# A change to a kernel

A Trainium2 kernel in raw Bass. Each change is traced through the code before it is run; then its result is given, and at the end why.

## The inputs

From the reference program:

~~~python
D_MODEL = 1024
BATCH = 1
SEQ = 256
DEPTH = 2
N_EVEN = (DEPTH + 1) // 2
N_ODD = DEPTH // 2
NORM_EPS = 1e-6
SSD_HEAD_DIM = 64
SSD_HEADS = 16
SSD_GROUPS = 2
SSD_HEADS_PER_GROUP = SSD_HEADS // SSD_GROUPS
SSD_STATE = 128
SSD_CHUNK = 128
CONV_WIDTH = 4
D_SSM = SSD_HEADS * SSD_HEAD_DIM
CONV_DIM = D_SSM + 2 * SSD_GROUPS * SSD_STATE
GLA_HEADS = 4
GLA_KEY_DIM = D_MODEL // 2
GLA_VAL_DIM = D_MODEL
GLA_HEAD_K = GLA_KEY_DIM // GLA_HEADS
GLA_HEAD_V = GLA_VAL_DIM // GLA_HEADS
GLA_GATE_RANK = 16
GLA_GATE_NORM = 16.0
GLA_CHUNK = 64
IN_SIZES = (D_SSM, CONV_DIM, SSD_HEADS, GLA_KEY_DIM, GLA_KEY_DIM, GLA_VAL_DIM, GLA_VAL_DIM, GLA_GATE_RANK)
IN_COLS = sum(IN_SIZES)
MIX_WIDTH = D_SSM + GLA_VAL_DIM
MLA_HEADS = 16
MLA_NOPE = 64
MLA_ROPE = 32
MLA_V = 64
MLA_Q_RANK = 384
MLA_KV_RANK = 256
ROPE_THETA = 10000.0
ATTN_BLOCK = 128
FFN_HIDDEN = -(-(8 * D_MODEL) // (3 * 256)) * 256
N_RET_HEADS = 4
RET_HEAD_DIM = 128
RET_WIDTH = N_RET_HEADS * RET_HEAD_DIM
def setup_inputs(seed=0):
    out = dict(first_inputs(seed))
    for name, value in second_inputs(seed + 1).items():
        if name != "x":
            out[name + "_2"] = value
    return out
def setup_inputs(seed=0):
    import zlib
    import numpy as np
    out = dict(_drawn_inputs(seed))
    spreads = {}
    factors = {'ssd_norm': 3.811,
     'gla_gk_b': 2.731,
     'gla_norm': 6.016,
     'mix_norm_odd': 8.0,
     'q_lora_norm': 8.0,
     'kv_lora_norm': 8.0,
     'q_nope_norm': 8.0,
     'q_rope_norm': 8.0,
     'k_nope_norm': 8.0,
     'k_rope_norm': 8.0,
     'ffn_norm': 2.72,
     'ret_norm_g_2': 31.237,
     'pool_scale_2': 22.693,
     'conv_b_pw1_2': 31.591,
     'conv_b_dw_2': 46.308,
     'conv_ln_g_2': 108.736,
     'conv_ln_b_2': 200.0,
     'conv_b_pw2_2': 200.0,
     'mixer_norm_g_2': 2.877,
     'ffn_norm_g_2': 8.0}
    for name, (base, spread) in spreads.items():
        noise = np.random.default_rng([zlib.crc32(name.encode()), seed]).standard_normal(out[name].shape)
        drawn = base * np.exp(spread * noise) if base else spread * noise
        out[name] = jnp.asarray(drawn.astype(out[name].dtype))
    for name, factor in factors.items():
        out[name] = (out[name] * factor).astype(out[name].dtype)
    return out
~~~

## The kernel

This version passes the check below. Parts that the changes do not touch are left out, as marked.

~~~python
from contextlib import ExitStack
import numpy as np
import concourse.bass as bass
from concourse import mybir
F32 = mybir.dt.float32
F32R = mybir.dt.float32r
I32 = mybir.dt.int32
U32 = mybir.dt.uint32
ALU = mybir.AluOpType
ACT = mybir.ActivationFunctionType
AX = mybir.AxisListType.X
P = 128
# ... lines 13 to 99 left out
    def at(self, name):
        return self.value.get(name, (None, 0))
# ... lines 102 to 112 left out
        self.turn = 0
        self.tenant = {}
        self.kept = set()
        self.spots = spots
    def take(self, name, bank=None, keep=False):
# ... lines 118 to 122 left out
        gone = self.tenant.get(bank)
        self.tenant[bank] = name + ".gone"
        self.spots[name] = bank
# ... lines 126 to 130 left out
        self.arena, self.at = arena, 0
# ... lines 132 to 142 left out
def f32(ap):
    return ap.bitcast(F32)
# ... lines 145 to 153 left out
        self.S = room(1536, 2, 3)
# ... lines 155 to 186 left out
        self.PT = [room(512) for _ in range(2)]
# ... lines 188 to 240 left out
MLA_BLOCKS = [("q", 0, 16, 32, 64), ("q", 0, 8, 64, 0), ("q", 8, 8, 64, 0), ("k", 0, 8, 64, 0), ("k", 8, 8, 64, 0),
              ("v", 0, 8, 64, 0), ("v", 8, 8, 64, 0)]
MLA_ROUNDS = [x for h in range(0, 16, 4) for x in ((0, h, 4), (1, h, 2), (1, h + 2, 2))]
# ... lines 244 to 246 left out
def build(nc, d_x, d_ws, d_cols, d_c0, d_c1, d_c2, d_gkw2, d_poolw, d_rows, d_pos, d_diag, d_out):
    ctx = ExitStack()
    with ctx:
# ... lines 250 to 254 left out
        both = sb("both", [P, SLOTS, 512], F32R)
        ahi, alo = both[:, :, 0:256], both[:, :, 256:512]
# ... lines 257 to 273 left out
        sig, at, last = tally.sig, tally.at, tally.last
        spots = {}
# ... lines 276 to 287 left out
        def col(name, i=0, n=1, parts=P):
            if name == "gains":
                return raw[:, 0, 256 + i:257 + i]
            a = COLS[name][0] + i
            return cols[0:parts, a:a + n]
        def width(n):
            return PLAN[abs(n)][2] * PLAN[abs(n)][4]
        def bank(name):
            return banks[spots.get(name, 0)]
# ... lines 297 to 313 left out
        def sp_program(e):
# ... lines 315 to 323 left out
            for p, n in enumerate(ORDER[3:], 3):
# ... lines 325 to 347 left out
                if old == 0:
                    e.wait_ge(*at("xlo0.7"))
# ... lines 350 to 360 left out
        def pe_program(e):
            ring = Ring(spots)
            def claim(name, b=None, keep=False):
                b, gone = ring.take(name, b, keep)
                if gone:
                    e.wait_ge(*at(gone))
                return banks[b]
# ... lines 368 to 382 left out
            def stationary(key, n, b, done):
                wh, wl = weights(n)
                for i in range(2):
                    for k in range(8):
                        if n == 1 and i == 0 and k in (2, 4, 6):
                            e.wait_ge(*at({2: "lo1.c", 4: "lo1.b", 6: "lo1.d"}[k]))
                        m = mm3(b[:, 256 * i:256 * i + 256], wh[:, k, 128 * i:128 * i + 128],
                                wl[:, k, 128 * i:128 * i + 128], ahi[:, k, :], alo[:, k, :], k == 0, k == 7)
                m.then_inc(*sig(key, done, f"done{n}"))
            def paired(key, n, names, spot, done, mid=None):
                wh, wl = weights(n)
                for i in range(2):
# ... lines 395 to 397 left out
                    for k in range(8):
# ... lines 399 to 401 left out
                        m = e.matmul(b[:, 256:512], wl[:, k, fs], ahi[:, k, :], start=False, stop=k == 7,
                                     skip_group_check=True)
                    m.then_inc(*sig(key, f"{done}.{i}", *([f"done{n}"] if i else [])))
            def moving(key, n, bs, ncols, k0, done=None, first=None, mid=None, at_k=2):
                wh, wl = weights(n)
                kk = PLAN[n][2]
                for k in range(kk):
# ... lines 409 to 412 left out
                    for t in range(2):
                        m = mm3(bs[t][:, 0:ncols], ahi[:, k0 + k, 128 * t:128 * t + 128],
                                alo[:, k0 + k, 128 * t:128 * t + 128], wh[:, k, :], wl[:, k, :],
# ... lines 416 to 419 left out
            def rows_out(key, s, n, bs, slots, ready, first, final, mid=None):
                wh, wl = weights(n)
                for i, (t, c) in enumerate(((0, 0), (1, 0), (0, 1), (1, 1)) if mid else ((0, 0), (0, 1), (1, 0), (1, 1))):
                    if mid and i == 3:
                        mid()
                    for k, slot in enumerate(slots):
                        if i == 0:
                            e.wait_ge(*at(ready[k]))
                        m = mm3(bs[2 * t + c][:, :], ahi[:, slot, 128 * t:128 * t + 128],
                                alo[:, slot, 128 * t:128 * t + 128], wh[:, k, half(c)], wl[:, k, half(c)],
# ... lines 430 to 432 left out
                m.then_inc(*sig(key, f"done{n}", f"sum{s}.11"))
            def turn_half(key, s, c):
                for t in range(2):
# ... lines 436 to 442 stand in the diff
                    if j % 2:
                        m.then_inc(*sig(key, f"xT{s}.{j // 2}"))
            def opened(key, n, names, done, s):
                wh, wl = weights(n)
                for k0 in (0, 4):
                    for i in range(2):
# ... lines 449 to 451 left out
                        for k in range(k0, k0 + 4):
# ... lines 453 to 457 left out
                            m = e.matmul(b[:, 256:512], wl[:, k, fs], ahi[:, k, :], start=False, stop=k == 7,
# ... lines 459 to 471 left out
            def ssd_stage():
# ... lines 473 to 477 left out
                bs = [claim(f"xT0.{i}") for i in range(4)]
                for t in range(2):
                    for j in range(8):
                        if j in (0, 3):
                            e.wait_ge(*at(f"xn{t}{j // 3}"))
                        o = 256 * (j % 2) + 128 * t
                        m = tr(bs[j // 2][:, o:o + 128], T.zs[:, t, 128 * j:128 * j + 128])
                        if t and j % 2:
# ... lines 486 to 492 stand in the diff
                def turn_xs(t, c):
                    b = claim(f"xs{t}{c}")
                    e.wait_ge(*at("conv2"))
# ... lines 496 to 512 left out
                def outputs(n):
# ... lines 514 to 537 left out
                    ring.kept.discard(spots[f"Y{c}{g}"])
# ... lines 539 to 565 left out
                def head(h, spot=None):
                    vs = slice(256 * h, 256 * h + 256)
                    s_ = T.S[:, h % 2]
                    b = claim(f"o{h}", spot)
                    e.wait_ge(*at(f"S{h}"))
# ... lines 571 to 618 left out
                def turn(j):
# ... lines 620 to 623 left out
                for c in range(4):
# ... lines 625 to 637 left out
                    else:
                        head(3, 5)
                        turn(0)
# ... lines 641 to 653 left out
                turn(1)
                bs = open_out(0)
                ring.over = (0, 1, 2, 3)
                for j in range(8):
# ... lines 658 to 660 left out
                    if j < 6:
                        turn(j + 2)
# ... lines 663 to 684 left out
            def mla_stage():
                key, T = "pe.mla", mla
                ring.over, ring.turn = tuple(range(8)), 6
# ... lines 688 to 695 left out
                def project(bi):
                    kind, h0, nh, d, o0 = MLA_BLOCKS[bi]
# ... lines 698 to 701 left out
                    for t in range(2):
                        b = claim(f"pj{bi}.{t}")
                        for k in range(kk):
# ... lines 705 to 707 left out
                            m = mm3(b[:, :], ahi[:, slot, 128 * t:128 * t + 128], alo[:, slot, 128 * t:128 * t + 128],
                                    wh[:, k, cc:cc + 512], wl[:, k, cc:cc + 512], k == 0, k == kk - 1)
                        fin = t == 1 and (kind == "q" or bi in (4, 6))
# ... lines 711 to 717 stand in the diff
                            for t in range(2):
                                m = tr(b[0:96, 256 * i + 128 * t:256 * i + 128 * t + 128], src[:, t, 2 * hp + i, :])
                        m.then_inc(*sig(key, f"{name}T{hp}"))
# ... lines 721 to 727 stand in the diff
                        m = e.matmul(b[:, nk * h:nk * h + nk], T.qT[0:96, h0 + h, 128 * t:128 * t + 128],
                                     T.kT[0:96, h0 + h, 0:nk], start=True, stop=True)
                    m.then_inc(*sig(key, f"Sm{i}"))
                def turn_p(i):
# ... lines 732 to 735 left out
                    m.then_inc(*sig(key, f"PT{i}"))
                def mix(i):
                    t, h0, nh = MLA_ROUNDS[i]
                    j = i // 3
                    if i % 3 == 0:
                        claim(f"mix{j}", (4, 5, 0, None)[j], keep=True)
                    ob = bank(f"mix{j}")
# ... lines 743 to 749 stand in the diff
                            m = e.matmul(ob[:, 64 * hh:64 * hh + 64], T.PT[i % 2][:, pp:pp + 128],
                                         T.v[:, kt, 64 * (h0 + h):64 * (h0 + h) + 64], start=kt == 0, stop=kt == t)
                    m.then_inc(*sig(key, f"mixm{i}"))
                    if i % 3 == 1 and j:
                        ring.kept.discard(spots[f"mix{j - 1}"])
                    if i == 11:
                        ring.kept.discard(spots["mix3"])
                def turn(j):
                    turn_slots(key, f"at{j}", lambda t, i: T.o[:, t, 128 * (2 * j + i):128 * (2 * j + i) + 128], 2,
                               f"att{j}")
                def out(j, mid=None):
                    rows_out(key, 2, CHUNK["w_o", j], bs, OUT_SLOTS[j], (f"alo{j}.0", f"alo{j}.1"), j == 0, j == 3, mid)
# ... lines 762 to 765 left out
                for hp in range(3):
                    turn_heads(hp)
                for i in range(12):
                    if i == 11:
                        ring.over = (0, 1, 2, 3)
# ... lines 771 to 776 stand in the diff
                        turn_p(i - 2)
                    if 3 <= i < 11:
                        mix(i - 3)
                    if i in (8, 10):
                        turn(i // 2 - 4)
# ... lines 782 to 787 left out
                out(1, lambda: turn(2))
                mix(10)
                mix(11)
                out(2, lambda: turn(3))
                out(3, lambda: turn_half("pe.ffn1", 3, 0))
            def ret_stage():
                key, T = "pe.ret", ret
                ring.over, ring.turn = tuple(range(8)), 6
                def turn_qk(name, src):
                    for hp in range(2):
                        b = claim(f"r{name}t{hp}")
                        e.wait_ge(*at(f"r{name}1"))
                        for i in range(2):
                            for t in range(2):
                                h = 2 * hp + i
                                m = tr(b[:, 256 * i + 128 * t:256 * i + 128 * t + 128],
                                       src[:, t, 128 * h:128 * h + 128])
                        m.then_inc(*sig(key, f"r{name}T{hp}"))
# ... lines 806 to 883 left out
            def conf_stage():
# ... lines 885 to 911 left out
                def turn(t, c, spot):
# ... lines 913 to 960 left out
                for ft in (5, 6, 7):
                    ring.take(f"acc{ft}", 5 + ft % 3)
# ... lines 963 to 967 left out
                taps(7, "tp7.1", 4, slice(128, 256), 10, lambda: turn(0, 0, 3))
                turn(0, 1, 2)
# ... lines 970 to 972 left out
                out_part(0, 1, b0, lambda: turn(1, 0, 1))
                turn(1, 1, 0)
# ... lines 975 to 988 left out
        def act_program(e):
            def hi(n):
# ... lines 991 to 995 left out
                e.activation(split_parts(n)[0], raw_part(n), ACT.Copy).then_inc(*sig("act.hi", f"hi{n}"))
            def run(key, name, out, a, func, **kw):
                e.activation(out, a, func, **kw).then_inc(*sig(key, *([name] if name else [])))
            def own():
                e.wait_ge(*last("act"))
            def squares(key, s, t, c, spot):
                e.wait_ge(*at(xname(s, t, c)))
                i = 2 * t + c
                run(key, f"sq{s}.{t}{c}", banks[spot][:, :], xt[:, t, half(c)], ACT.Square, scale=1.0 / 32.0,
# ... lines 1005 to 1007 left out
            def fill_x(key, s, gname, g0, part=range(4)):
                for i in part:
                    e.wait_ge(*at(f"xT{s}.{i}"))
                    for j in range(2):
                        k = 2 * i + j
                        run(key, f"xhi{s}.{k}", ahi[:, k, :], bank(f"xT{s}.{i}")[:, 256 * j:256 * j + 256], ACT.Copy,
                            scale=col(gname, g0 + k))
            def opening(key, s, gname, g0, n):
                squares(key, s, 0, 0, 4)
                squares(key, s, 1, 0, 6)
                fill_x(key, s, gname, g0, (0, 1))
                hi(n)
                squares(key, s, 0, 1, 5)
                fill_x(key, s, gname, g0, (2, 3))
                squares(key, s, 1, 1, 7)
            def fill(key, turned, slots, names, gains, free=None):
# ... lines 1024 to 1026 left out
                for j, slot in enumerate(slots):
                    kw = {} if gains[j] is None else {"scale": gains[j]}
                    run(key, names[j], ahi[:, slot, :], bank(turned)[:, 256 * j:256 * j + 256], ACT.Copy, **kw)
            def ssd_stage():
                key, T = "act.ssd", ssd
                e.dma_start(ident, d_c0[:, 0:128]).then_inc(*sig("act.ident", "in.ident", by=16))
                for t in range(2):
                    squares(key, 0, t, 0, 2 * t)
                for t in range(2):
# ... lines 1036 to 1042 stand in the diff
                hi(2)
                def exps(n):
                    e.wait_ge(*at(f"d{n}"))
                    run(key, f"e{n}", T.M[:, n % 3, :], T.M[:, n % 3, :], ACT.Exp)
                def pv_copy(g):
                    e.wait_ge(*at(f"pvm{g}"))
                    run(key, f"pv{g}", T.pv[:, g, :], bank(f"pv{g}")[:, :], ACT.Copy)
# ... lines 1050 to 1058 left out
                for j in range(6):
# ... lines 1060 to 1064 left out
                    run(key, None, T.xbc[:, 2 * j:2 * j + 2, 3:259], cut(b[:, :], 2), ACT.Copy)
                    for i in range(2):
                        ft = 2 * j + i
                        run(key, f"acc{ft}", T.acc[:, ft, :], b[:, 256 * i:256 * i + 256], ACT.Identity,
                            scale=col("conv_w", 36 + ft), bias=col("conv_b", ft))
                    tally.value[f"cv{j}.gone"] = at(f"acc{2 * j + 1}")
                    if j == 1:
                        e.wait_ge(*at("nabs"))
                        run(key, "u", T.u, T.nabs, ACT.Exp)
                        run(key, "ea", T.ea[:, 0:16], col("a_log", 0, 16), ACT.Exp)
                    if j == 2:
# ... lines 1076 to 1078 left out
                        for h in range(4):
                            run(key, f"X{h}", T.X[:, 256 * h:256 * h + 256],
                                bank(f"gk{h // 2}")[:, 256 * (h % 2):256 * (h % 2) + 256], ACT.Identity,
                                bias=col("gk_b", h))
# ... lines 1083 to 1091 left out
                for i, dst in enumerate((T.k, T.k, T.q, T.q)):
                    hi(9 + i)
                    e.wait_ge(*at(f"kq{i}"))
                    run(key, f"kq{i}.gone", dst[:, half(i % 2)], bank(f"kq{i}")[:, :], ACT.Copy)
# ... lines 1096 to 1100 left out
                    else:
                        for c in range(2):
                            e.wait_ge(*at(f"xsT{i - 2}{c}"))
                            run(key, f"xs{i - 2}{c}.gone", T.xs[:, i - 2, half(c)], bank(f"xs{i - 2}{c}")[:, :],
                                ACT.Copy)
                    if i == 3:
                        e.wait_ge(*at("btT"))
                        run(key, "bt", T.bt[:, :, :], cut(bank("bt")[:, 0:256], 2), ACT.Copy)
                        tally.value["bt.gone"] = at("bt")
                for c in range(2):
                    hi(13 + 2 * c)
                    if c == 0:
                        e.wait_ge(*at("cum"))
                        run(key, "g1", T.U, T.X, ACT.Exp, scale=1.0 / 16)
                    else:
                        exps(1)
                        e.wait_ge(*at("Uend"))
                        run(key, "g3", T.U, T.U, ACT.Exp, scale=1.0 / 16)
                        run(key, "g2", T.X, T.X, ACT.Exp, scale=-1.0 / 16)
# ... lines 1120 to 1127 left out
                def turn(j):
                    slots = [(8 + 2 * j) % 12, (9 + 2 * j) % 12]
                    gains = [col("gla_norm", i) if j < 4 else col("ssd_norm", 2 * (j - 4) + i) for i in range(2)]
# ... lines 1131 to 1172 left out
            def ffn_stage(f):
# ... lines 1174 to 1179 left out
                for j in range(12):
                    if j < 11:
# ... lines 1182 to 1201 left out
                        for i in range(2):
                            run(key, f"f{f}.hhi{j}.{i}", ahi[:, 8 + (2 * j + i) % 4, :],
                                ffn.hh[:, j % 2, 256 * i:256 * i + 256], ACT.Copy)
# ... lines 1205 to 1214 left out
            def mla_stage():
# ... lines 1216 to 1222 left out
                for t in range(2):
                    e.wait_ge(*at(f"r2.{t}"))
                    run(key, f"dq0.{t}.gone", T.cq[:, t, 0:384], bank(f"dq0.{t}")[:, 0:384], ACT.Copy,
                        scale=st[:, 4 + t:5 + t])
                fill(key, "cqT.0", [8, 9], ["cqhi0", "cqhi1"], [col("q_lora", 0), col("q_lora", 1)])
                fill(key, "cqT.1", [10], ["cqhi2"], [col("q_lora", 2)])
# ... lines 1229 to 1232 left out
                for t in range(2):
                    run(key, f"dq1.{t}.gone", T.cq[:, t, 384:672], bank(f"dq1.{t}")[:, 0:288], ACT.Copy,
                        scale=st[:, 4 + t:5 + t])
# ... lines 1236 to 1240 left out
                def values(bi):
                    for t in range(2):
                        e.wait_ge(*at(f"pjm{bi}.{t}"))
                        run(key, f"pj{bi}.{t}.gone", T.v[:, t, 512 * bi - 2560:512 * bi - 2048], bank(f"pj{bi}.{t}")[:, :],
                            ACT.Copy, scale=st[:, 10 + t:11 + t])
                    tally.value[f"mla.v{bi - 5}"] = at(f"pj{bi}.1.gone")
                for bi in range(5):
                    for t in range(2):
# ... lines 1249 to 1257 left out
                        run(key, f"hsq{i}", T.sqb[t], bank(f"pj{bi}.{t}")[:, :], ACT.Square, scale=st[:, a:a + 1])
                        if 0 < i < 9:
                            root(key, i - 1)
                    if bi == 0:
                        fill(key, "kvT.0", [11, 0], ["kvhi0", "kvhi1"], [col("kv_lora", 0), col("kv_lora", 1)])
                run(key, None, T.stats[:, 127:128], eps, ACT.Exp)
                def turn_heads(hp):
                    e.wait_ge(*at(f"qT{hp}"))
                    run(key, f"qh{hp}", T.qT[0:96, 2 * hp:2 * hp + 2, :], cut(bank(f"qt{hp}")[0:96, :], 2), ACT.Copy,
                        scale=col("qfull", 0, 1, 96))
                    tally.value[f"qt{hp}.gone"] = at(f"qh{hp}")
                def attend(i):
                    t, h0, nh = MLA_ROUNDS[i]
                    nk = 128 * (t + 1)
                    S = T.Sb[i % 3]
                    e.wait_ge(*at(f"m{i}"))
                    for h in range(nh):
                        c = 16 * t + h0 + h
# ... lines 1276 to 1286 stand in the diff
                    turn_heads(hp)
                hi(CHUNK["w_o", 0])
                def turn(j):
                    fill(key, f"at{j}.0", OUT_SLOTS[j], [f"ahi{j}.0", f"ahi{j}.1"], [None, None])
                for i in range(12):
# ... lines 1292 to 1300 left out
                    if i in (8, 10):
                        turn(i // 2 - 4)
# ... lines 1303 to 1307 left out
                turn(2)
                hi(CHUNK["w_o", 3] + 1)
                turn(3)
            def root(key, i):
                bi, (kind, h0, nh, d, o0) = i // 2, MLA_BLOCKS[i // 2]
                a = 16 * i if i < 2 else 32 + 8 * (i - 2)
                e.wait_ge(*at(f"red{i}"))
                run(key, f"root{i}", mla.stats[:, a:a + nh], mla.stats[:, a:a + nh], ACT.Sqrt, scale=1.0 / d, bias=eps)
            def ret_stage():
                key, T = "act.ret", ret
                opening(key, 4, "mixer_norm_g", 0, CHUNK["ret_w_in", 1])
                for i, dst in enumerate((T.q, T.k, T.v, T.u, T.g)):
# ... lines 1320 to 1325 left out
                    if i == 3:
                        for hp in range(2):
                            e.wait_ge(*at(f"rkT{hp}"))
                            run(key, f"rkh{hp}", T.kT[:, 2 * hp:2 * hp + 2, :], cut(bank(f"rkt{hp}")[:, :], 2), ACT.Copy)
                            tally.value[f"rkt{hp}.gone"] = at(f"rkh{hp}")
                    if i:
                        hi(n + 3)
                    if i == 4:
                        tally.value["ru"] = at("rp3.1.gone")
                        for j in range(2):
                            e.wait_ge(*at(f"pom{j}"))
                            run(key, f"yT{j}", T.yT[:, 2 * j:2 * j + 2, :], cut(bank(f"po{j}")[:, :], 2), ACT.Copy)
                            tally.value[f"po{j}.gone"] = at(f"yT{j}")
                        for j in range(2):
                            fill(key, f"pw.{j}", [8 + 2 * j, 9 + 2 * j], [f"phi{2 * j}", f"phi{2 * j + 1}"],
                                 [col("pool_scale", 2 * j), col("pool_scale", 2 * j + 1)])
                    e.wait_ge(*at(f"rpm{i}"))
                    for t in range(2):
                        if i == 0:
                            e.wait_ge(*at(f"r4.{t}"))
                        run(key, f"rp{i}.{t}.gone", dst[:, t, :], bank(f"rp{i}.{t}")[:, :],
                            ACT.Silu if i == 4 else ACT.Copy, scale=st[:, 4 + t:5 + t])
# ... lines 1348 to 1350 left out
                    if i == 2:
                        for hp in range(2):
                            e.wait_ge(*at(f"rqT{hp}"))
                            run(key, f"rqh{hp}", T.qT[:, 2 * hp:2 * hp + 2, :], cut(bank(f"rqt{hp}")[:, :], 2), ACT.Copy)
                            tally.value[f"rqt{hp}.gone"] = at(f"rqh{hp}")
                    if i == 3:
                        e.wait_ge(*at("rstm"))
                        run(key, "sta", T.sta, bank("rst")[:, :], ACT.Copy)
# ... lines 1359 to 1363 left out
                for j in range(2):
                    fill(key, f"roT.{j}", [4 + 2 * j, 5 + 2 * j], [f"rhi{2 * j}", f"rhi{2 * j + 1}"],
                         [col("ret_norm", 2 * j), col("ret_norm", 2 * j + 1)])
                hi(CHUNK["mix_w_out", 2] + 2)
            def conf_stage():
                key, T = "act.conf", conf
                def rounded(t, a, b):
                    for k in range(a, b):
                        e.wait_ge(*at(f"xT6.{t}{k // 2}"))
                        run(key, f"xhi6.{k}.{t}", ahi[:, k, 128 * t:128 * t + 128],
                            bank(f"xT6.{t}{k // 2}")[:, 128 * (k % 2):128 * (k % 2) + 128], ACT.Copy,
                            scale=col("mixer_norm_g", 8 + k))
# ... lines 1376 to 1381 left out
                def products(ft, a, b):
                    for i in range(a, min(b, ON_POOL[ft])):
                        w = 1 + ON_DVE[ft] + i
                        if i == 0:
                            if ft >= 3:
                                e.wait_ge(*at(f"part.gone{ft - 3}"))
                            run(key, f"part{ft}", T.part[:, ft % 3, :], T.up[:, ft, w:w + 256], ACT.Copy,
                                scale=col("w_dw", 8 * w + ft))
# ... lines 1390 to 1392 left out
                        run(key, f"prod{made[0]}", T.prod[:, made[0] % NX, :], T.up[:, ft, w:w + 256], ACT.Copy,
                            scale=col("w_dw", 8 * w + ft))
# ... lines 1395 to 1405 left out
                def first_tap(ft):
                    e.wait_ge(*at(f"up{ft}"))
                    e.wait_ge(*at(f"acc{ft - 3}.gone" if ft >= 3 else "sq6.11"))
                    run(key, f"tap0.{ft}", bank(f"acc{ft}")[:, 0:256], T.up[:, ft, 0:256], ACT.Identity,
                        scale=col("w_dw", ft), bias=col("b_dw", ft))
# ... lines 1411 to 1424 left out
                def turn(t):
                    s = slice(128 * t, 128 * t + 128)
                    for ft in range(8):
                        e.wait_ge(*at(f"ctm{t}{ft // 4}"))
                        run(key, f"cz{ft}.{t}", T.cv[:, ft, s], bank(f"ct{t}{ft // 4}")[:, 128 * (ft % 4):128 * (ft % 4) + 128],
                            ACT.Silu, scale=col("ln_g", ft), bias=col("ln_b", ft))
                        if ft:
                            e.wait_ge(*at(f"cz{ft - 1}.{t}"))
                            run(key, f"chi{ft - 1}.{t}", ahi[:, ft - 1, s], T.cv[:, ft - 1, s], ACT.Copy)
# ... lines 1434 to 1436 left out
                    run(key, f"chi7.{t}", ahi[:, 7, s], T.cv[:, 7, s], ACT.Copy)
                e.wait_ge(*at("nb0"))
                run(key, "dn01", T.dn[:, 0, half(1)], bank("ln01")[:, :], ACT.Identity, scale=T.mv[:, 1:2], bias=st[:, 132:133])
                tally.value["ln01.gone"] = at("dn01")
                turn(0)
                turn(1)
# ... lines 1443 to 1453 left out
            for t, c in ((0, 0), (0, 1), (1, 1)):
                e.wait_ge(*at(f"xg{t}{c}"))
                e.wait_ge(*at(f"r8.{t}"))
                run("act.end", f"end.{t}{c}", final_x[:, t, half(c)], final_x[:, t, half(c)], ACT.Copy, scale=st[:, 4 + t:5 + t])
        def dve_program(e):
            def own():
                e.wait_ge(*last("dve"))
            def lo(n, a=0, b=None):
# ... lines 1462 to 1466 left out
                e.tensor_tensor(l[:, a:b], raw_part(n)[:, a:b], f32(h[:, a:b]), ALU.subtract).then_inc(
# ... lines 1468 to 1475 left out
            def stt(key, names, out, a, s, b, op0, op1):
                e.scalar_tensor_tensor(out=out, in0=a, scalar=s, in1=b, op0=op0, op1=op1).then_inc(*sig(key, *names))
# ... lines 1478 to 1481 left out
            def sum_squares(key, s, t):
                e.wait_ge(*at(f"sq{s}.{t}1"))
                stt(key, [f"ss{s}.{t}"], st[:, 4 + t:5 + t], st[:, 2 * t:2 * t + 1], EPS, st[:, 2 * t + 1:2 * t + 2], ALU.add,
                    ALU.add)
            def fill_x(key, s, gname, g0, part=range(8)):
                for k in part:
                    i, j = k // 2, k % 2
                    e.wait_ge(*at(f"xhi{s}.{2 * i + 1}"))
                    stt(key, [f"xlo{s}.{k}"] + ([f"xT{s}.{i}.gone"] if j else []), alo[:, k, :],
                        bank(f"xT{s}.{i}")[:, 256 * j:256 * j + 256], col(gname, g0 + k), f32(ahi[:, k, :]), ALU.mult,
                        ALU.subtract)
            def fill(key, turned, slots, his, los, gains):
                for j, slot in enumerate(slots):
                    names = [los[j]] + ([turned + ".gone"] if j == len(slots) - 1 else [])
                    src = bank(turned)[:, 256 * j:256 * j + 256]
                    e.wait_ge(*at(his[-1]))
                    if gains[j] is None:
                        tt(key, names, alo[:, slot, :], src, f32(ahi[:, slot, :]), ALU.subtract)
                    else:
                        stt(key, names, alo[:, slot, :], src, gains[j], f32(ahi[:, slot, :]), ALU.mult, ALU.subtract)
            def gained(t, c):
                e.wait_ge(*at(f"x8.{t}{c}"))
# ... lines 1504 to 1509 left out
            def opening(key, s, gname, g0, n):
# ... lines 1511 to 1513 left out
                fill_x(key, s, gname, g0, range(4))
                residual(key, s - 1, 1, (1,))
                lo(n, *((0, 1024) if s % 2 else ()))
                fill_x(key, s, gname, g0, range(4, 8))
# ... lines 1518 to 1521 left out
            def ssd_stage():
# ... lines 1523 to 1528 left out
                                           in1=xt[:, t, 512:1024], op0=ALU.mult, op1=ALU.mult,
                                           accum_out=st[:, i:i + 1]).then_inc(*sig(key, f"sq0.{t}1"))
                    e.wait_ge(*at(f"sq0.{t}0"))
                    sum_squares(key, 0, t)
# ... lines 1533 to 1539 stand in the diff
                e.wait_ge(*at("in.cols"))
                lo(2)
                e.wait_ge(*at("in.c0"))
                e.wait_ge(*at("small"))
                copy(key, ["gl", "small.gone"], T.glT[0:32, :], bank("small")[0:32, 0:256])
                def conv(j):
                    for w in range(3):
                        for ft in (2 * j, 2 * j + 1):
                            e.wait_ge(*at(f"cvd{ft}" if w else f"acc{ft}"))
                            stt(key, ["conv", f"cvd{ft}"], T.acc[:, ft, :], T.xbc[:, ft, w:w + 256],
                                col("conv_w", 12 * w + ft), T.acc[:, ft, :], ALU.mult, ALU.add)
                def decays(n):
# ... lines 1552 to 1556 left out
                    for i in range(4):
                        h = 16 * c + 8 * g + 4 * hh + i
                        ts(key, [f"d{n}", f"dec{n}.gone"], T.M[:, n % 3, 128 * i:128 * i + 128],
                           bank(f"dec{n}")[:, 128 * i:128 * i + 128], T.acol[:, h:h + 1], ALU.subtract, 0.0, ALU.min)
# ... lines 1561 to 1589 left out
                def states(h):
                    s_ = T.S[:, h % 2]
# ... lines 1592 to 1597 left out
                    stt(key, [f"stB{h}.gone"], s_[:, 1, :], s_[:, 0, :], T.dec[:, 4 * h + 1:4 * h + 2],
                        bank(f"stB{h}")[:, 0:256], ALU.mult, ALU.add)
                    own()
                    stt(key, [f"S{h}", f"stA{h}.gone"], s_[:, 2, :], s_[:, 1, :], T.dec[:, 4 * h + 2:4 * h + 3],
                        bank(f"stA{h}")[:, 256:512], ALU.mult, ALU.add)
                def head(h):
# ... lines 1604 to 1606 left out
                    for t in range(2):
                        i = 12 + 2 * h + t
                        stt(key, [f"yg{h}", f"o{h}.gone"], T.gs[:, t, vs], bank(f"o{h}")[:, 256 * t:256 * t + 256],
                            st[:, i:i + 1], T.gs[:, t, vs], ALU.mult, ALU.mult)
                for j in range(6):
                    lo(3 + j)
                    conv(j)
                    if j == 0:
                        e.wait_ge(*at("glT"))
                        for t in range(2):
                            tt(key, ["glT.gone"], T.dtr[:, 16 * t:16 * t + 16], bank("glT")[:, 32 * t + 16:32 * t + 32],
                               col("dt_bias", 0, 16), ALU.add)
# ... lines 1619 to 1730 left out
                def turn(j):
                    slots = [(8 + 2 * j) % 12, (9 + 2 * j) % 12]
                    gains = [col("gla_norm", i) if j < 4 else col("ssd_norm", 2 * (j - 4) + i) for i in range(2)]
# ... lines 1734 to 1813 left out
            def mla_stage():
# ... lines 1815 to 1820 left out
                for i, (tab, a) in enumerate(((T.cos, 0), (T.sin, 16), (T.cos, 16), (T.sin, 0))):
                    tt(key, ["tabs"], T.tabs[4 + i], tab, bc(col("k_rope_norm", a, 16), [P, 2, 16], 1), ALU.mult)
                tt(key, [], T.cosq[:, :, 0:16], T.cos, bc(col("q_rope_norm", 0, 16), [P, 2, 16], 1), ALU.mult)
                tt(key, [], T.cosq[:, :, 16:32], T.cos, bc(col("q_rope_norm", 16, 16), [P, 2, 16], 1), ALU.mult)
                stt(key, [], T.sinq[:, :, 0:16], T.sin, -1.0, bc(col("q_rope_norm", 16, 16), [P, 2, 16], 1), ALU.mult, ALU.mult)
                tt(key, [], T.sinq[:, :, 16:32], T.sin, bc(col("q_rope_norm", 0, 16), [P, 2, 16], 1), ALU.mult)
                fill(key, "cqT.0", [8, 9], ["cqhi0", "cqhi1"], ["cqlo0", "cqlo1"], [col("q_lora", 0), col("q_lora", 1)])
                fill(key, "cqT.1", [10], ["cqhi2"], ["cqlo2"], [col("q_lora", 2)])
# ... lines 1829 to 1835 left out
                def turn_up(i):
                    e.wait_ge(*at(f"root{i}"))
                    if i < 8:
                        recip(key, [], scales(i))
                def finish(i):
                    bi, t = i // 2, i % 2
                    kind, h0, nh, d, o0 = MLA_BLOCKS[bi]
                    dst = (T.qt if kind == "q" else T.kf)[:, t, h0:h0 + nh, o0:o0 + d]
                    names = {0: ["qrope0"], 1: ["qrope1"], 7: ["heads0"], 9: ["heads1"]}.get(i, [])
                    a = (8 if kind == "q" else 10) + t
                    own()
                    stt(key, [f"pj{bi}.{t}.gone"] + names, dst, cut(bank(f"pj{bi}.{t}")[:, :], nh), st[:, a:a + 1],
                        bc(scales(i), [P, nh, d], 2), ALU.mult, ALU.mult)
                for bi in range(5):
                    for t in range(2):
                        i = 2 * bi + t
                        if i >= 2:
                            turn_up(i - 2)
# ... lines 1854 to 1856 left out
                        if i >= 2:
                            finish(i - 2)
                    if bi == 0:
                        fill(key, "kvT.0", [11, 0], ["kvhi0", "kvhi1"], ["kvlo0", "kvlo1"],
                             [col("kv_lora", 0), col("kv_lora", 1)])
                def turn_heads(hp):
                    e.wait_ge(*at(f"kT{hp}"))
                    ts(key, [f"kh{hp}", f"kt{hp}.gone"], T.kT[0:96, 2 * hp:2 * hp + 2, :], cut(bank(f"kt{hp}")[0:96, :], 2),
                       col("kfull", 0, 1, 96), ALU.mult, sc, ALU.mult)
                def attend(i):
                    t, h0, nh = MLA_ROUNDS[i]
                    nk = 128 * (t + 1)
                    S = T.Sb[i % 3]
                    m = mx[:, 16 * t + h0:16 * t + h0 + nh]
                    e.wait_ge(*at(f"Sm{i}"))
                    if i >= 3:
                        e.wait_ge(*at(f"PT{i - 3}"))
                    tt(key, [f"S{i}.gone"], cut(S, nh), cut(bank(f"S{i}")[:, :], nh),
                       bc(T.maskadd[:, 256 - nk:256], [P, nh, nk], 1), ALU.add)
# ... lines 1876 to 1882 stand in the diff
                        for c in range(2):
                            copy(key, [f"cp{i}.{c}"] + ([f"P{i}.gone"] if c else []), T.PT[1][:, 256 * c:256 * c + 256],
                                 bank(f"P{i}")[:, 256 * c:256 * c + 256])
                def mix(j):
# ... lines 1887 to 1889 left out
                    own()
                    tt(key, [f"mix{j}.gone", f"att{j}"],
                       T.o[:, :, 256 * j:256 * j + 256].rearrange("p t (h d) -> p t h d", h=4),
# ... lines 1893 to 1902 stand in the diff
                    attend(i)
                    if i in HEADS_AT:
                        turn_heads(HEADS_AT[i])
# ... lines 1906 to 1909 left out
                    if i in (8, 10):
                        turn(i // 2 - 4)
# ... lines 1912 to 1915 left out
                turn(2)
                mix(3)
                lo(CHUNK["w_o", 3] + 1)
                turn(3)
            def ret_stage():
# ... lines 1921 to 1924 left out
                def angles(off, dst, name):
# ... lines 1926 to 1931 left out
                    ts(key, [], T.kk, T.kk, 12582912.0, ALU.subtract)
                    own()
                    stt(key, [], fl, T.kk, -p1, T.ang, ALU.mult, ALU.add)
                    own()
                    stt(key, [], fl, T.kk, -p2, fl, ALU.mult, ALU.add)
                    own()
                    stt(key, [], fl, T.kk, -p3, fl, ALU.mult, ALU.add)
# ... lines 1939 to 1942 left out
                def rotate(src, rot, t, name):
# ... lines 1944 to 1951 left out
                    tt(key, [], r4[:, :, 0:64], r4[:, :, 0:64], tmp4, ALU.subtract)
# ... lines 1953 to 1967 left out
                def outputs():
# ... lines 1969 to 1979 left out
                    for j in range(2):
                        fill(key, f"pw.{j}", [8 + 2 * j, 9 + 2 * j], [f"phi{2 * j}", f"phi{2 * j + 1}"],
                             [f"plo{2 * j}", f"plo{2 * j + 1}"], [col("pool_scale", 2 * j), col("pool_scale", 2 * j + 1)])
# ... lines 1983 to 2373 left out
    for name, key in (("qfull", "q_nope_norm"), ("kfull", "k_nope_norm")):
# ... lines 2375 to 2410 left out
~~~

## The check

Each version is built for the chip and then run in the instruction-level simulator with its race detector on. The run must end, and the outputs must be finite and agree with the reference within bounds. A version can fail by a data race, a semaphore race, a deadlock, NaN or inf, wrong values, a read of memory that it has not written, or a refusal by the build. The simulator fills memory that was never written with NaN and refuses most reads of bytes that still belong to an earlier tile.

## Change 1, to the kernel above

~~~diff
--- before.py
+++ after.py
@@ -436,7 +436,7 @@
                     e.wait_ge(*at(xname(s, t, c)))
                 for j in range(4 * c, 4 * c + 4):
                     if j % 2 == 0:
-                        b = claim(f"xT{s}.{j // 2}", (j // 2) if s % 2 or not c else j // 2 + 2)
+                        b = claim(f"xT{s}.{j // 2}", 2 + j // 2 % 2 if s % 2 else j // 2 if not c else j // 2 + 2)
                     for t in range(2):
                         o = 256 * (j % 2) + 128 * t
                         m = tr(b[:, o:o + 128], xt[:, t, 128 * j:128 * j + 128])
@@ -486,7 +486,7 @@
                             m.then_inc(*sig(key, f"xT0.{j // 2}"))
                 b = claim("small")
                 wh, wl = weights(0)
-                for k in range(8):
+                for k in (0, 2, 4, 6, 1, 3, 5, 7):
                     e.wait_ge(*at(f"xlo0.{k}"))
                     m = mm3(b[0:32, 0:256], wh[:, k, :], wl[:, k, :], ahi[:, k, :], alo[:, k, :], k == 0, k == 7)
                 m.then_inc(*sig(key, "small", "done0"))
@@ -711,7 +711,7 @@
                         m.then_inc(*sig(key, f"pjm{bi}.{t}", *([f"done{n}"] if fin else [])))
                 def turn_heads(hp):
                     for name, src in (("q", T.qt), ("k", T.kf)):
-                        b = claim(f"{name}t{hp}")
+                        b = claim(f"{name}t{hp}", spots["qt0"] if (name, hp) == ("k", 2) else None)
                         e.wait_ge(*at("heads.rope" if name == "q" else "k.rope"))
                         e.wait_ge(*at(f"heads{hp // 4}"))
                         for i in range(2):
@@ -721,7 +721,7 @@
                 def attend(i):
                     t, h0, nh = MLA_ROUNDS[i]
                     nk = 128 * (t + 1)
-                    b = claim(f"S{i}")
+                    b = claim(f"S{i}", None if i else spots["kt0"])
                     e.wait_ge(*at(f"qh{(h0 + nh - 1) // 2}"))
                     e.wait_ge(*at(f"kh{(h0 + nh - 1) // 2}"))
                     for h in range(nh):
@@ -743,7 +743,7 @@
                     e.wait_ge(*at(f"mla.v{h0 // 8}"))
                     for h in range(nh):
                         if h % (nh // 2) == 0:
-                            e.wait_ge(*at(f"cp{i}.{h // (nh // 2)}" if i % 2 else f"cp{i}"))
+                            e.wait_ge(*at(f"cp{i}.{h // (nh // 2)}" if i % 2 and i != 7 else f"cp{i}"))
                         hh = 4 * t + (h0 + h) % 4
                         for kt in range(t + 1):
                             pp = 128 * (h * (t + 1) + kt)
@@ -771,6 +771,7 @@
                     attend(i)
                     if i == 0:
                         project(6)
+                        ring.turn += 2
                     if i in HEADS_AT:
                         turn_heads(HEADS_AT[i])
                     if i >= 2:
@@ -1036,7 +1037,11 @@
                     e.wait_ge(*at(f"r0.{t}"))
                     run(key, f"xn{t}0", T.zs[:, t, 0:384], xt[:, t, 0:384], ACT.Copy, scale=st[:, 4 + t:5 + t])
                 e.wait_ge(*at("raw0"))
-                fill_x(key, 0, "gains", 0)
+                for k in (0, 2, 4, 6, 1, 3, 5, 7):
+                    i, j = k // 2, k % 2
+                    e.wait_ge(*at(f"xlo0.{k - 1}" if j else f"xT0.{i}"))
+                    run(key, f"xhi0.{k}", ahi[:, k, :], bank(f"xT0.{i}")[:, 256 * j:256 * j + 256], ACT.Copy,
+                        scale=col("gains", k))
                 e.wait_ge(*at("raw1"))
                 e.activation(whi[:, 1, 1024:2048], raw[:, 1, 1024:2048], ACT.Copy).then_inc(*sig("act.hi", "hi1.b"))
                 e.wait_ge(*at("in.cols"))
@@ -1276,11 +1281,11 @@
                         run(key, f"exp{i}", S[:, nk * h:nk * h + nk], S[:, nk * h:nk * h + nk], ACT.Exp,
                             bias=mx[:, c:c + 1], accum_out=sums[:, c:c + 1])
                 def turn_p(i):
-                    if i % 2 == 0:
+                    if i % 2 == 0 or i == 7:
                         e.wait_ge(*at(f"PT{i}"))
                         if i >= 2:
                             e.wait_ge(*at(f"mixm{i - 2}"))
-                        run(key, f"cp{i}", T.PT[0], bank(f"P{i}")[:, :], ACT.Copy)
+                        run(key, f"cp{i}", T.PT[i % 2], bank(f"P{i}")[:, :], ACT.Copy)
                         tally.value[f"P{i}.gone"] = at(f"cp{i}")
                 values(5)
                 for hp in range(3):
@@ -1533,7 +1538,12 @@
                 for t in range(2):
                     e.wait_ge(*at(f"r0.{t}"))
                     ts(key, [f"xn{t}1"], T.zs[:, t, 384:1024], xt[:, t, 384:1024], st[:, 4 + t:5 + t], ALU.mult)
-                fill_x(key, 0, "gains", 0)
+                for k in (0, 2, 4, 6, 1, 3, 5, 7):
+                    i, j = k // 2, k % 2
+                    e.wait_ge(*at(f"xhi0.{k}"))
+                    stt(key, [f"xlo0.{k}"] + ([f"xT0.{i}.gone"] if j else []), alo[:, k, :],
+                        bank(f"xT0.{i}")[:, 256 * j:256 * j + 256], col("gains", k), f32(ahi[:, k, :]), ALU.mult,
+                        ALU.subtract)
                 e.wait_ge(*at("hi1.b"))
                 for a, x in ((1024, "lo1.b"), (1536, "lo1.d")):
                     tt(key, [x], wlo[:, 1, a:a + 512], raw[:, 1, a:a + 512], f32(whi[:, 1, a:a + 512]), ALU.subtract)
@@ -1876,7 +1886,7 @@
                     own()
                     e.tensor_reduce(m, cut(S, nh), AX, ALU.max, negate=True).then_inc(*sig(key, f"m{i}"))
                 def turn_p(i):
-                    if i % 2:
+                    if i % 2 and i != 7:
                         e.wait_ge(*at(f"PT{i}"))
                         if i >= 2:
                             e.wait_ge(*at(f"mixm{i - 2}"))
@@ -1893,10 +1903,13 @@
                        bank(f"mix{j}")[:, :].rearrange("p (t h d) -> p t h d", t=2, h=4),
                        bc(s, [P, 2, 4, 64], 3), ALU.mult)
                 for hp in range(3):
-                    if hp < 2:
-                        turn_up(8 + hp)
-                        finish(8 + hp)
+                    if hp == 0:
+                        turn_up(8)
+                        finish(8)
                     turn_heads(hp)
+                    if hp == 1:
+                        turn_up(9)
+                        finish(9)
                 def turn(j):
                     fill(key, f"at{j}.0", OUT_SLOTS[j], [f"ahi{j}.0", f"ahi{j}.1"], [f"alo{j}.0", f"alo{j}.1"], [None, None])
                 for i in range(12):
~~~

### Trace

1. The hunks, in diff order.
 a. PE `turn_half`: for odd `s`, xT{s}.0..3 go to banks 2,3,2,3 instead of 0,1,2,3. Even `s` keeps 0,1,4,5.
 b. PE `small` in stage 0: k order 0,2,4,6,1,3,5,7.
 c. PE MLA `turn_heads`: `kt2` is forced onto `qt0`'s bank.
 d. PE `attend(0)`: `S0` is forced onto `kt0`'s bank.
 e. PE `mix(7)` waits `cp7`, not `cp7.0`/`cp7.1`.
 f. PE after `project(6)`: `ring.turn += 2`.
 g. ACT stage 0 fill: reordered, and odd k waits `xlo0.{k-1}`.
 h. ACT `turn_p(7)` now copies P7 into `T.PT[1]`.
 i. DVE stage 0 fill: reordered, one wait `xhi0.{k}` each.
 j. DVE `turn_p` skips 7.
 k. DVE: `turn_up(9)`/`finish(9)` move from before to after `turn_heads(1)`.

2. Hunk a, reuse. For s=3, j=0,1 fill xT3.0 in bank 2; j=2,3 fill xT3.1 in bank 3; j=4 claims bank 2 and j=6 bank 3. `claim` takes the old tenant's `.gone`, here xT3.0.gone, which DVE `fill_x` raises with xlo3.1 after waiting xhi3.1. Both readers of the whole bank are therefore finished before PE writes again. The kernel's `bank(name)` resolves each name separately, so two names on one bank give no confusion.

3. Hunk a, can it deadlock? PE `turn_half(3,1)` waits xT3.0.gone. DVE `opening` runs `fill_x(range(4))` before `residual(key, s - 1, 1, (1,))`, and ACT `opening` runs `fill_x` parts (0,1) before the c=1 squares. PE sends the c=0 half as `mid` of `out(3, ...)`, ahead of the last output quarter. x(3,1,1), which `turn_half(3,1)` waits for anyway, comes from the DVE residual behind that fill. The new wait is implied by an older one. No cycle is found.

4. Hunk a, are banks 2,3 free in the c=0 half? In MLA `ring.over = (0, 1, 2, 3)` confines temporaries, and `squares` of odd stages use 4..7. This fits output sums in 4..7, though the lines opening them are left out. For s=7 the conf turns use 3,2,1,0, so the tenants of 2 and 3 are the earlier turned blocks. `opened`'s claim lines are left out. c=1 already used 2,3 before the change, so an accumulator held open across it would already have blocked.

5. Hunks b, g, i together. ACT trips: k=0 waits xT0.0; 2, 4, 6 wait xT0.1, .2, .3; k=1 waits xlo0.0; 3, 5, 7 wait xlo0.2, .4, .6. DVE trips in the same order wait xhi0.k, then raise xlo0.k. Cycle? xhi0.1 needs xlo0.0, which needs xhi0.0, which needs only PE. Middle: xhi0.3 needs xlo0.2. Last: xhi0.7 needs xlo0.6, and DVE can reach it after xhi0.6. Both streams advance.

6. Bank conflict in that fill? Bank xT0.0 is read by ACT for k=0, by DVE for k=0 after xhi0.0, by ACT for k=1 after xlo0.0, and by DVE after xhi0.1. The Trainium skill's PSUM page counts read against read in one bank and quadrant as a collision; the odd wait closes exactly that pair. While DVE is on k=0, ACT is on k=2 in another bank. `.gone` is attached to odd k, the later one in each bank.

7. PE `small`: mm3 flags `k == 0` and `k == 7` still meet the first and last trips. Each trip waits xlo0.k, which followed xhi0.k, so both halves of `ahi`/`alo` are ready. After eight trips all have been waited for, so later stationary work has its operands. SP's `at("xlo0.7")` protects `raw[:, 0]`, where `gains` sit. xlo0.7 is still DVE's last fill, and it waited xhi0.7, ACT's last reader. This closes.

8. Hunks e, h, j. Round 7 is (1, 8, 2): nk=256, P7 has 4 blocks of 128, filling 512 columns. ACT writes all of `T.PT[1]`, the shape and tile that two DVE copies filled. It waits PT7 and mixm5, the last reader of `PT[1]`. mixm5 itself followed both cp5 copies, so the earlier write is ordered too. DVE's cp9 waits mixm7, and mix(7) waits cp7. P7.gone now points to cp7. PSUM read and SBUF write are legal for ACT.

9. Is cp7 issued, and can ACT stall? ACT's loop body is partly left out. The guard sits inside `turn_p`, which suggests a call for every round; the calls are not printed. PE runs `turn_p(7)` at i=9, after mix(5) at i=8, and needs cp7 at i=10. With the ACT call at the matching trip, both its waits are earlier PE work. No cycle is visible.

10. Hunks c, d, f: banks. Let the last eight projection claims pj2.0..pj5.1 occupy b..b+7. Then qt0=b, kt0=b+1, qt1=b+2, kt1=b+3, qt2=b+4. Before: kt2=b+5, S0=b+6, pj6.0=b+7, pj6.1=b, next b+1. Now, if forced claims do not step the turn: kt2=b, S0=b+1, pj6.0=b+5, pj6.1=b+6, then +2 skips b+7 and b, next b+1. The rotation rejoins exactly, which explains the 2. Could turn run off `over`? `ring.over` shrinks to four at i=11 with no turn reset, so the use must reduce it; `take` itself is left out.

11. New tenants. kt2 waits qt0.gone = qh0 on ACT, which needs only qT0. S0 waits kt0.gone = kh0 on DVE, already issued before `attend(0)`. Both lookups `spots["qt0"]` and `spots["kt0"]` follow their claims. The next claim on b+1 now waits S0.gone, from DVE `attend(0)`, behind only Sm0 for i<3. pj6.0 on b+5 waits pj4.1.gone.

12. Hunk k: DVE `turn_heads(1)` waits kT1 before giving pj4.1.gone. Does kT1 need it? kt1 is on pj3.1's bank, freed by finish(7), and `turn_heads(1)` on PE waits heads{1//4} = heads0, raised by finish(7). heads1 (finish 9) is needed from hp=4. qt2 needs pj4.0.gone, from finish(8), kept at hp 0. kt2, which formerly needed pj4.1.gone, moved away. finish(9) writes `T.kf` heads 8..15, which hp 0..2 never read. finish(9) precedes DVE `turn_heads(2)`, so `project(6)` gets its bank.

13. Later claims meet pj6.0 and pj6.1 at b+5 and b+6, sooner than before. For example P0 may wait pj6.0.gone from ACT `values(6)`. Its place in ACT's loop is left out. A stall needs it to stand behind an ACT wait for PT0; PE projects 6 at i=0, and nothing printed shows such an order.

14. Weighing: no race or wrong value is found. The riskiest new access is kt2 over qt0's bank along with the delayed finish(9); it is closed by `tally.value[f"qt{hp}.gone"] = at(f"qh{hp}")` and by heads0 coming from finish(7). The remaining doubt is a slot deadlock in left-out ring lines or the place of `values(6)`. The forecast is a pass.

Verdict before the run: it passes the check (chance of passing: 85 in 100).

### Result

The version passed the check.

## Why change 1 passed

A near version failed with a data race:

~~~text
PsumBankConflict: PSUM bank conflict (core 0): DVE READ(pb0) and the earlier Activation READ(pb0) both use PSUM bank 0, partitions 0-31, and nothing orders them: the earlier instruction is Activation instruction #7 and engine DVE is only synchronized with Activation instructions through #6.
Prior Instruction I-10988 : ACT Activation out=[dt.float32r@both_set+512:[[6144, 128], [1, 256]]] in=[dt.float32@pb0_set+256:[[512, 128], [1, 256]], 0, dt.float32@raw_set+257:[[6144, 128], [1, 1]], 0] func=ActivationFunctionType.Copy  update:S[s_act_ssd]++1
[cut]
~~~

From that version to this one (the hunks that bear on the fault; 2 others are left out):

~~~diff
--- before.py
+++ after.py
@@ -1038,5 +1038,9 @@
                     run(key, f"xn{t}0", T.zs[:, t, 0:384], xt[:, t, 0:384], ACT.Copy, scale=st[:, 4 + t:5 + t])
                 e.wait_ge(*at("raw0"))
-                fill_x(key, 0, "gains", 0)
+                for k in (0, 2, 4, 6, 1, 3, 5, 7):
+                    i, j = k // 2, k % 2
+                    e.wait_ge(*at(f"xlo0.{k - 1}" if j else f"xT0.{i}"))
+                    run(key, f"xhi0.{k}", ahi[:, k, :], bank(f"xT0.{i}")[:, 256 * j:256 * j + 256], ACT.Copy,
+                        scale=col("gains", k))
                 e.wait_ge(*at("raw1"))
                 e.activation(whi[:, 1, 1024:2048], raw[:, 1, 1024:2048], ACT.Copy).then_inc(*sig("act.hi", "hi1.b"))
@@ -1488,5 +1492,5 @@
                 for k in part:
                     i, j = k // 2, k % 2
-                    e.wait_ge(*at(f"xhi{s}.{k}"))
+                    e.wait_ge(*at(f"xhi{s}.{2 * i + 1}"))
                     stt(key, [f"xlo{s}.{k}"] + ([f"xT{s}.{i}.gone"] if j else []), alo[:, k, :],
                         bank(f"xT{s}.{i}")[:, 256 * j:256 * j + 256], col(gname, g0 + k), f32(ahi[:, k, :]), ALU.mult,
@@ -1496,5 +1500,5 @@
                     names = [los[j]] + ([turned + ".gone"] if j == len(slots) - 1 else [])
                     src = bank(turned)[:, 256 * j:256 * j + 256]
-                    e.wait_ge(*at(his[j]))
+                    e.wait_ge(*at(his[-1]))
                     if gains[j] is None:
                         tt(key, names, alo[:, slot, :], src, f32(ahi[:, slot, :]), ALU.subtract)
@@ -1535,5 +1539,10 @@
                     e.wait_ge(*at(f"r0.{t}"))
                     ts(key, [f"xn{t}1"], T.zs[:, t, 384:1024], xt[:, t, 384:1024], st[:, 4 + t:5 + t], ALU.mult)
-                fill_x(key, 0, "gains", 0)
+                for k in (0, 2, 4, 6, 1, 3, 5, 7):
+                    i, j = k // 2, k % 2
+                    e.wait_ge(*at(f"xhi0.{k}"))
+                    stt(key, [f"xlo0.{k}"] + ([f"xT0.{i}.gone"] if j else []), alo[:, k, :],
+                        bank(f"xT0.{i}")[:, 256 * j:256 * j + 256], col("gains", k), f32(ahi[:, k, :]), ALU.mult,
+                        ALU.subtract)
                 e.wait_ge(*at("hi1.b"))
                 for a, x in ((1024, "lo1.b"), (1536, "lo1.d")):
~~~

The place that could most easily break is stage 0's fill, where ACT and DVE both read each `xT0` bank. PSUM bank × quadrant is the unit: the skill's PSUM page counts two engines' accesses there as a collision, reads against reads included, and the message applies the same rule.

In the near version DVE waits only `xhi{s}.{k}`, while ACT's `fill_x` issues both halves of a bank back to back. After `xhi0.0`, DVE may read bank 0 while ACT still reads its second half. The message shows that pair: the ACT read is at `pb0_set+256`, writing `both_set+512`, which is `ahi[:, 1, :]`, scaled by `raw_set+257`. That is k=1, instruction #7, with DVE synchronized only through #6. DVE's operand is not printed; it is likely its k=0 read.

Here, for odd k, ACT waits `xlo0.{k - 1}`, so k=1 starts only after DVE's k=0 read of that bank. DVE's k=1 read waits `xhi0.1`. Between its k=0 and k=1 reads ACT works on k=2, 4 and 6, in the other banks. The fills that go through DVE's `fill_x` and `fill` are kept right by `e.wait_ge(*at(f"xhi{s}.{2 * i + 1}"))` and `e.wait_ge(*at(his[-1]))`, which hold DVE off until ACT has finished the whole bank. Those two lines already stand in the kernel before the change.

On a chip. No chip run of this version is shown, and a pass in the simulator leaves that open.

The trace in hindsight. The forecast was right. Step 6 decided it: the odd-k wait closes the read pair that the near version's run reports. Recounted in step 10: with pj2.0 on b, kt2 moves from b+5 to b and S0 from b+6 to b+1, and the next free claim is b+1 both before and after. That step supposes that forced claims do not step the turn, since `take` is left out. Steps 4, 9, 11 and 13 also rested partly on left-out lines: the `opened` claims, ACT's calls of `turn_p`, and the places of `project` and `values(6)`. The pass settles the doubts about a slot deadlock and about whether cp7 is issued, in the simulator only.

To carry over. When two engines read halves of one PSUM bank and a change reorders them or loosens a wait, check each pair of reads per bank in both directions, including the first engine's next read against the second engine's current one.
